# A change to a kernel

A Trainium2 kernel in raw Bass. Each change is traced through the code before it is run; then its result is given, and at the end why.

## The inputs

From the reference program:

~~~python
D_MODEL = 1024
BATCH = 1
SEQ = 256
DEPTH = 2
GRID_W = 64
CTX_LEN = 256
N_HEADS = 8
N_KV_HEADS = 2
HEAD_DIM = 128
Q_PER_KV = N_HEADS // N_KV_HEADS
ROPE_THETA = 10000.0
Q_BLOCK = 128
GLA_HEADS = 4
GLA_DK = D_MODEL // 2 // GLA_HEADS
GLA_DV = D_MODEL // GLA_HEADS
GLA_RANK = 16
GLA_TAU = 16.0
GLA_CHUNK = 64
CONV_CH = D_MODEL
CONV_WIDTH = 31
D_FF = -(-8 * D_MODEL // (3 * 256)) * 256
ALPHA = (2.0 * DEPTH) ** 0.25
BETA = (8.0 * DEPTH) ** -0.25
NORM_EPS = 1e-6
ATT_Q = N_HEADS * HEAD_DIM
ATT_KV = N_KV_HEADS * HEAD_DIM
GLA_K = GLA_HEADS * GLA_DK
GLA_V = GLA_HEADS * GLA_DV
N_BRANCH = 3
MEM_SPLITS = (ATT_KV, ATT_KV, GLA_K, GLA_V, 2 * GLA_RANK)
REST_SPLITS = (ATT_Q, GLA_K, GLA_V, 2 * CONV_CH, N_BRANCH * D_MODEL)
MEM_COLS = sum(MEM_SPLITS)
IN_COLS = MEM_COLS + sum(REST_SPLITS)
HEAD_DIM_2 = 64
FOX_HEADS = 4
NSA_HEADS = 8
NSA_KV_GROUPS = 2
DIL_HEADS = 4
MIX_WIDTH = (FOX_HEADS + NSA_HEADS + DIL_HEADS) * HEAD_DIM_2
ROPE_THETA_2 = 500000.0
def setup_inputs(seed=0):
    out = dict(first_inputs(seed))
    for name, value in second_inputs(seed + 1).items():
        if name != "x":
            out[name + "_2"] = value
    return out
def setup_inputs(seed=0):
    import zlib
    import numpy as np
    out = dict(_drawn_inputs(seed))
    spreads = {}
    factors = {'ctx': 3.836,
     'c_ctx': 3.323,
     'b_ada': 3.673,
     'q_norm': 39.428,
     'k_norm': 42.207,
     'gla_w_a2': 8.0,
     'gla_b_a': 5.391,
     'gla_norm': 60.843,
     'conv_b_dw': 8.0,
     'conv_ln_g': 31.841,
     'conv_ln_b': 28.435,
     'b_nsa_gate_2': 8.0,
     'cmp_pos_k_2': 4.086,
     'conv_b_2': 4.732}
    for name, (base, spread) in spreads.items():
        noise = np.random.default_rng([zlib.crc32(name.encode()), seed]).standard_normal(out[name].shape)
        drawn = base * np.exp(spread * noise) if base else spread * noise
        out[name] = jnp.asarray(drawn.astype(out[name].dtype))
    for name, factor in factors.items():
        out[name] = (out[name] * factor).astype(out[name].dtype)
    return out
~~~

## The kernel

This version passes the check below. Parts that the changes do not touch are left out, as marked.

~~~python
from contextlib import ExitStack
import numpy as np
import concourse.bass as bass
from concourse import mybir
ALU = mybir.AluOpType
ACT = mybir.ActivationFunctionType
AXX = mybir.AxisListType.X
F32 = mybir.dt.float32
F32R = mybir.dt.float32r
BF16 = mybir.dt.bfloat16
I32 = mybir.dt.int32
P = 128
DEPTH = 2
# ... lines 14 to 33 left out
class Signal:
    def __init__(self, sem, step=1):
        self.sem, self.step, self.n, self.at, self.final = sem, step, 0, {}, False
    def up(self, *label):
        self.n += self.step
        self.at[label] = self.n
        return self.sem, self.step
    def also(self, *label):
        self.at[label] = self.n
    def to(self, *label):
        return self.sem, (self.at[label] if self.final else self.at.get(label, 1))
class Waits:
    def __init__(self, engine):
        self.engine, self.reached = engine, {}
    def wait_ge(self, sem, value):
        if self.reached.get(sem, 0) < value:
            self.reached[sem] = value
            self.engine.wait_ge(sem, value)
# ... lines 52 to 67 left out
def of(t, at=0, n=512):
    if len(t.shape) == 3:
        return lambda k, c: t[:, k, c]
    return lambda k, c: t[:, at + n * k + c.start:at + n * k + c.stop]
def among(*tiles):
    return lambda k, c: tiles[k][:, c]
def program(nc, A, out):
    with ExitStack() as ctx:
        def sb(name, shape, dt=F32):
            return ctx.enter_context(nc.sbuf_tensor(name, shape, dt))
# ... lines 78 to 88 left out
        CM = sb("CM", [P, 8, P])
# ... lines 90 to 93 left out
        HTR = over("HTR", [P, 8, 512], at_ht)
        HTH = over("HTH", [P, 8, 512], at_z)
        ZR = over("ZR", [P, 7168], at_z)
# ... lines 97 to 101 left out
        ARR = over("ARR", [P, 20480], at_ar)
        ROPE = sb("ROPE", [P, 2, 256])
# ... lines 104 to 112 left out
        banks = [ctx.enter_context(nc.psum_tensor(f"PS{i}", [P, 512], F32))[:, :] for i in range(8)]
        ONES, M1024, M256, M128, IDENT, R1, R2, _ = (CM[:, i, :] for i in range(8))
        EPS_COL = COL[:, NCOL:NCOL + 1]
        XA, CA, BOTH = slice(0, 256), slice(256, 512), slice(0, 512)
        X = XA
# ... lines 118 to 123 left out
        def view(a, n, m, src=None):
            return (AR if src is None else src)[:, a:a + n * m].rearrange("p (k n) -> p k n", k=n)
# ... lines 126 to 133 left out
        p_block, p_ada, p_norm, p_gla, p_att, p_mix = (
            signal(n) for n in ("pe_block", "pe_ada", "pe_norm", "pe_gla", "pe_att", "pe_mix"))
        a_upper, a_ada, a_norm, a_gla, a_att, a_merge, a_ffn, a_mix = (
            signal(n) for n in ("act_upper", "act_ada", "act_norm", "act_gla", "act_att", "act_merge", "act_ffn",
                                "act_mix"))
        d_ada, d_norm, d_gla, d_att, d_conv, d_merge, d_ffn, d_mix = (
# ... lines 140 to 144 left out
        bank_of, stage_block = {}, {}
        def ps(*label):
            return banks[bank_of.get(label, 0)]
# ... lines 148 to 159 left out
        ATB = [view(19456 + 512 * i, 2, 256) for i in range(2)]
# ... lines 161 to 177 left out
        SQ = [AR[:, 17408 + 512 * i:17920 + 512 * i] for i in range(6)]
        MXC, NMC, DEN, REC = (SM[:, 64 + 16 * i:80 + 16 * i] for i in range(4))
# ... lines 180 to 187 left out
        HN = (of(HTH2), of(HTR))
# ... lines 189 to 197 left out
        QK = view(0, 16, 256)
# ... lines 199 to 205 left out
        MIX = view(10240, 8, 256)
        PB = [AR[:, 12288 + 384 * i:12672 + 384 * i] for i in range(4)]
        PQ = [AR[:, 13824 + 384 * i:14208 + 384 * i] for i in range(4)]
# ... lines 209 to 211 left out
        TB = [AR[:, 17920 + 512 * i:18432 + 512 * i] for i in range(4)]
# ... lines 213 to 221 left out
        DQ, CQM = CBF[:, 512:896], CBF[:, 896:1024]
        LFT = SM[:, 272:296].rearrange("p (a t h) -> p a t h", a=3, t=2)
        MX, NMX, DN, RC = (SM[:, 32 + 48 * i:80 + 48 * i].rearrange("p (u q) -> p u q", q=2) for i in range(4))
# ... lines 225 to 242 stand in the diff
            qcols = cols_of(l)
            return ([("w_k", ct, KT[:, ct, :], BOTH, "k_norm") for ct in range(2)]
                    + [("w_q", ct, QT[:, ct, qcols], qcols, "q_norm") for ct in range(8)])
        def tensor(e):
            pe = Waits(e)
            turn, in_turn, held = [0], [6], {}
# ... lines 249 to 252 left out
            def take(*label, until):
                i = turn[0] % in_turn[0]
                turn[0] += 1
                return bank(i, *label, until=until)
            def bank(i, *label, until):
                if i in held:
                    pe.wait_ge(*held[i][0].to(*held[i][1:]))
                held[i] = until
                bank_of[label] = i
                return banks[i]
            def mm(out_, lhsT, rhs, start, stop):
                return e.matmul(out_, lhsT, rhs, start=start, stop=stop)
# ... lines 265 to 268 left out
            def load(src, width, split=True):
# ... lines 270 to 282 left out
            def project(name, l, ct, src, ready, cols, until, kt_total=8):
# ... lines 284 to 286 left out
                for k0 in range(0, kt_total, 8):
                    k = min(8, kt_total - k0)
                    n, up, low = load(A[name][l, ct, :, k0 * P:(k0 + k) * P], k * P)
                    for j in range(k):
                        kt = k0 + j
# ... lines 292 to 295 left out
                        last = mm(o, low[:, w], hi(kt, cols), False, kt == kt_total - 1)
# ... lines 297 to 299 left out
            def project_tok(name, l, g, tiles, width, per, src, ready, until):
                os_ = [take(name, l, g, t, until=until(t)) for t in tiles]
                hi, lo = src
                for q in range(8 // per):
                    n, up, low = load(A[name][l, g * (8 // per) + q, :, 0:per * width], per * width)
                    pe.wait_ge(*ready(per * q + per - 1))
                    for o, t in zip(os_, tiles):
                        o, x = o[:, 0:width], slice(t * P, t * P + P)
                        for j in range(per):
                            kt, w = per * q + j, slice(j * width, (j + 1) * width)
                            mm(o, hi(kt, x), up[:, w], kt == 0, False)
                            mm(o, lo(kt, x), up[:, w], False, False)
                            last = mm(o, hi(kt, x), low[:, w], False, kt == 7)
# ... lines 313 to 315 left out
            def ada_rows(a):
# ... lines 317 to 319 left out
                for q in range(4):
                    n, w, _ = load(A["w_ada"][l, 4 * g + q, :, :], 1024, False)
# ... lines 322 to 366 left out
            def gla_projections(l, ready):
# ... lines 368 to 370 left out
                n, up, low = load(A["w_glr"][l], 256)
# ... lines 372 to 414 left out
            def gla_outputs(l, seq, states):
# ... lines 416 to 459 left out
                def values(u):
# ... lines 461 to 482 left out
            def att_projections(l, ready):
                items = att_items(l)
                def raw(i):
                    name, ct, _, cols, _ = items[i]
# ... lines 487 to 498 left out
            def attend(l, who, q0, k0, nk):
                n = nk * P
                def weigh(u):
                    h, qt = u // 2, u % 2
                    o = take("score", l, who, u, until=(a_att, "exp", l, who, u))[:, 0:n]
                    pe.wait_ge(*d_att.to("rotated", l, 9))
                    pe.wait_ge(*a_att.to("v", l, 3))
                    mm(o, QT[:, h, q0 + qt * P:q0 + qt * P + P], KT[:, h // 4, k0:k0 + n], True, True).then_inc(
                        *p_att.up("score", l, who, u))
                def turn_over(u):
                    o = take("turn", l, who, u,
                             until=(d_att if u % 2 else a_att, "turned", l, who, u))
                    pe.wait_ge(*d_att.to("weighed", l, who, u))
                    for j in range(nk):
                        t = turned(o[:, j * P:j * P + P], SQ[u % 5][:, j * P:j * P + P], P)
                    t.then_inc(*p_att.up("turn", l, who, u))
                def values(u):
                    if u % 2 == 0:
                        return
                    h = u // 2
                    o = take("av", l, who, h, until=(a_att, "av", l, who, h))[:, 0:256]
                    pe.wait_ge(*a_att.to("turned", l, who, u - 1))
                    pe.wait_ge(*d_att.to("turned", l, who, u))
                    for j in range(nk):
                        t = mm(o, VT[:, k0 // P + j, (h // 4) * P:(h // 4) * P + P], PT[h % 3][:, j, :],
                               j == 0, j == nk - 1)
                    t.then_inc(*p_att.up("av", l, who, h))
# ... lines 526 to 557 left out
            for l in range(DEPTH):
                last = l == DEPTH - 1
# ... lines 560 to 611 left out
            def normed(nid, ready):
                o = take("rms", *nid, until=(a_norm, "rsd", *nid))[:, 0:256]
                for k in range(8):
                    pe.wait_ge(*a_norm.to("rsq", *nid, k))
                    t = mm(o, M1024, view({1: 14336, 2: 18432}[nid[1]], 8, 256)[:, k, :], k == 0, k == 7)
                t.then_inc(*p_norm.up("rms", *nid))
# ... lines 618 to 636 stand in the diff
                    pe.wait_ge(*d_mix.to("xw", l))
                    for c in range(4):
                        n, w, _ = load(A["w_cmp"][l, 4 * a + c], 1024, False)
# ... lines 640 to 643 left out
                        t.then_inc(*p_block.up(n))
                p_block.also("cmp", l)
            def compress_out(l):
# ... lines 647 to 651 left out
                t.then_inc(*p_mix.up("kcmp", l))
# ... lines 653 to 657 left out
                t.then_inc(*p_mix.up("vcmp", l))
            def compressed(l):
                for par in range(2):
                    rows = slice(64 * par, 64 * par + 64)
                    o = take("cscore", l, par, until=(d_mix, "pc", l, par))
                    pe.wait_ge(*a_mix.to("vcmp", l))
                    pe.wait_ge(*d_mix.to("rot", l, 7))
# ... lines 665 to 670 left out
                    t.then_inc(*p_mix.up("cscore", l, par))
            def compressed_over(l):
                for i in range(4):
                    o = take("pct", l, i, until=(a_mix, "pct", l, i))
                    pe.wait_ge(*d_mix.to("pcw", l))
                    for j in range(4):
# ... lines 677 to 683 stand in the diff
                    o = take("w2", l, u, until=(a_mix, "exp", l, u))
                    for i in (q, k):
                        sig, what = qk_ready(i)
                        pe.wait_ge(*sig.to(what, l, i))
                    mm(o[:, 0:384], IDB, DQ if kind == "dil" else MQ, True, False)
                    if kind == "fox":
# ... lines 690 to 694 left out
                    mm(o[:, 128:384], QK[r, q, 128:256], QK[r, k, 0:256], False, True).then_inc(
                        *p_mix.up("score", l, u))
                def turn_over(u):
                    o = take("t2", l, u, until=(d_mix if u % 2 else a_mix, "pb", l, u))
                    pe.wait_ge(*d_mix.to("weighed", l, u))
                    for d in (0, 128, 256):
                        t = turned(o[:, d:d + P], PQ[u % 4][:, d:d + P], P)
                    t.then_inc(*p_mix.up("turn", l, u))
# ... lines 703 to 711 stand in the diff
                        mm(o, VC, PCT[:, 2 * (o_ - 2) + par, :], True, False)
# ... lines 713 to 732 stand in the diff
                bm = bank(7, "mms", l, name, until=(a_mix, "sd", l, name))[:, 0:256]
                for ct in range(9):
                    if ct < 8:
                        project(name, l, ct, src, ready, X, (a_mix, "fsq", l, name, ct), kt_total)
                    if ct:
                        pe.wait_ge(*a_mix.to("fsq", l, name, ct - 1))
                        t = mm(bm, M1024, sq[:, ct - 1, :], ct == 1, ct == 8)
                t.then_inc(*p_mix.up("ms", l, name))
                in_turn[0] = 8
            in_turn[0] = 8
            ring("WH2")
# ... lines 744 to 751 stand in the diff
                    project("w_up", l, j, HN, h, X, (d_ffn, "conv", l, j))
                    project("w_up", l, j + NFF, HN, h, X, (d_ffn, "conv", l, j + NFF))
                mix_out(l, "w_down", FP2, lambda k: d_ffn.to("lo2", l, k), NFF, 14336)
        def scalar(e):
# ... lines 756 to 758 left out
            def uppers(n):
                while up_at[0] < min(n + 1, up_end[0]):
                    b = up_at[0]
                    up_at[0] += 1
                    _, width, name, j, before = blocks[b]
# ... lines 764 to 766 left out
                    if before is not None:
                        act.wait_ge(*p_block.to(before))
# ... lines 769 to 774 left out
            def product(*label):
                uppers(stage_block[label] + 2)
                act.wait_ge(*p_block.to(*label))
            def copy(out_, in_, f=ACT.Copy, bias=0.0, scale=1.0):
                return e.activation(out_, in_, f, bias=bias, scale=scale)
# ... lines 780 to 875 left out
            def gla_outputs(l, seq, states):
# ... lines 877 to 901 left out
                def values(u):
                    if u % 2:
                        h = u // 2
                        act.wait_ge(*g_ht.to(l))
                        act.wait_ge(*p_gla.to("value", l, seq, h))
                        copy(OG[:, 2 * h:2 * h + 2, c0:c0 + 256],
                             ps("value", l, seq, h).rearrange("p (k n) -> p k n", k=2)).then_inc(
                                 *a_gla.up("value", l, seq, h))
# ... lines 910 to 921 left out
            def att_projections(l):
                items = att_items(l)
                def raw(i):
                    name, ct, dst, cols, _ = items[i]
                    product(name, l, ct)
                    copy(dst, ps(name, l, ct)[:, 0:cols.stop]).then_inc(*a_att.up("raw", l, i))
# ... lines 928 to 942 left out
            def attend(l, who, q0, nk):
                n = nk * P
                def weigh(u):
                    c = slice(u, u + 1)
                    act.wait_ge(*d_att.to("max", l, who, u))
                    if u >= 5:
                        act.wait_ge(*p_att.to("turn", l, who, u - 5))
                    e.activation(SQ[u % 5][:, 0:n], ps("score", l, who, u)[:, 0:n], ACT.Exp, bias=NMC[:, c],
                                 scale=SCALE1, accum_out=DEN[:, c]).then_inc(*a_att.up("exp", l, who, u))
                def turn_over(u):
                    if u % 2 == 0:
                        h = u // 2
                        act.wait_ge(*p_att.to("turn", l, who, u))
                        if h >= 3:
                            act.wait_ge(*p_att.to("av", l, who, h - 3))
                        copy(PT[h % 3][:, 0:nk, 0:P], ps("turn", l, who, u)[:, 0:n].rearrange(
                            "p (k n) -> p k n", k=nk)).then_inc(*a_att.up("turned", l, who, u))
                def values(u):
                    if u % 2:
                        h = u // 2
                        act.wait_ge(*p_att.to("av", l, who, h))
                        copy(QT[:, h, q0:q0 + 256], ps("av", l, who, h)[:, 0:256]).then_inc(
                            *a_att.up("av", l, who, h))
# ... lines 966 to 1061 left out
            for l in range(DEPTH):
                last = l == DEPTH - 1
# ... lines 1064 to 1117 left out
            def normed(nid):
                l, i = nid
                for k in range(8):
# ... lines 1121 to 1124 left out
                    copy(view({1: 14336, 2: 18432}[i], 8, 256)[:, k, :], XT[:, k, X], ACT.Square).then_inc(
                        *a_norm.up("rsq", *nid, k))
                act.wait_ge(*p_norm.to("rms", *nid))
                root(RS[:, 0, 0:256], ps("rms", *nid)[:, 0:256],
                     d_norm.to("mul", "p", 1, 2, 7) if nid == (0, 1) else
                     d_mix.to("xt", *((l - 1, "w_down") if i == 1 else (l, "w_mix")), 7)).then_inc(
                         *a_norm.up("rsd", *nid))
                for k in range(8):
                    act.wait_ge(*d_norm.to("nmul", *nid, k))
                    copy(HN[0](k, X), HT[:, k, X]).then_inc(*a_norm.up("nhi", *nid, k))
            def projections2(l):
# ... lines 1136 to 1141 left out
                product("w_t0", l, 0)
# ... lines 1143 to 1145 left out
                act.wait_ge(*d_mix.to("t1", l, 1))
                copy(LFT[:, 1], LFT[:, 0], ACT.Abs).then_inc(*a_mix.up("lf1", l))
                act.wait_ge(*a_mix.to("lf1", l))
# ... lines 1149 to 1160 stand in the diff
                    for j in range(2):
                        copy(HID[:, a, j, :], ps("hid", l, a, j)[:, 0:30], ACT.Gelu_apprx_tanh).then_inc(
                            *a_mix.up("hid", l, a, j))
            def compress_out(l):
                act.wait_ge(*p_mix.to("kcmp", l))
# ... lines 1166 to 1168 left out
                act.wait_ge(*p_mix.to("vcmp", l))
                copy(VC, ps("vcmp", l)[0:15, 0:128]).then_inc(*a_mix.up("vcmp", l))
            def compressed(l):
                flat = PC.rearrange("p u q n -> p (u q) n")
                act.wait_ge(*d_mix.to("pcs", l))
                copy(flat, flat, ACT.Exp, scale=SCALE2).then_inc(*a_mix.up("pce", l))
            def compressed_over(l):
                for i in range(4):
                    act.wait_ge(*p_mix.to("pct", l, i))
                    copy(PCT[:, 2 * i:2 * i + 2, :], ps("pct", l, i)[0:15, :].rearrange("p (u n) -> p u n", u=2)).then_inc(
                        *a_mix.up("pct", l, i))
            def attention2(l):
                def weigh(u):
                    act.wait_ge(*d_mix.to("max", l, u))
                    if u >= 4:
                        act.wait_ge(*p_mix.to("turn", l, u - 4))
                    for qt, w in HALVES:
                        t = e.activation(PQ[u % 4][:, w], ps("w2", l, u)[:, w], ACT.Exp, bias=NMX[:, u, qt:qt + 1],
                                         scale=SCALE2, accum_out=DN[:, u, qt:qt + 1])
                    t.then_inc(*a_mix.up("exp", l, u))
                def turn_over(u):
                    if u % 2 == 0:
                        act.wait_ge(*p_mix.to("turn", l, u))
                        if u >= 4:
# ... lines 1193 to 1222 stand in the diff
                root(RS[:, 0, 0:256], ps("mms", l, name)[:, 0:256],
                     d_norm.to("nmul", l, 1 if name == "w_mix" else 2, 7)).then_inc(*a_mix.up("sd", l, name))
            def ffn2(l):
                def one(j):
                    product("w_up", l, j)
# ... lines 1228 to 1232 left out
                for j in range(NFF + 1):
# ... lines 1234 to 1238 left out
                    if j:
                        act.wait_ge(*d_ffn.to("ff2", l, j - 1))
                        copy(FP2[0](j - 1, X), FFV[:, j - 1, :]).then_inc(*a_ffn.up("hi2", l, j - 1))
            act.wait_ge(*p_block.to("w_ff_down", 1, 7))
            phase(4)
            for l in range(DEPTH):
# ... lines 1245 to 1254 stand in the diff
                mix_out(l, "w_down", 14336)
        def conv_tile(j):
            return TB[(j // NFF + 2 * (j % NFF)) % 4][:, 0:256]
        def vector(e):
            dve = Waits(e)
            ada_at = [0, 0, 0]
            def tt(out_, a, b, op):
                return e.tensor_tensor(out_, a, b, op)
# ... lines 1263 to 1268 left out
            def ada_mod(a):
# ... lines 1270 to 1273 left out
                tt(m, ps("ada_turn", a)[:, 0:8].rearrange("p (c n) -> p c n", n=2), bc(COL[:, c:c + 4], 2, 2),
                   ALU.add).then_inc(*d_ada.up("mod", a))
                if g // 2 in (1, 4):
                    dve.wait_ge(*d_ada.to("mod", a))
                    ts(m, m, 1.0, None, ALU.add).then_inc(*d_ada.up("one", a))
# ... lines 1279 to 1326 left out
            def gla_outputs(l, seq, states):
# ... lines 1328 to 1380 left out
                def grams(u):
# ... lines 1382 to 1384 left out
                    dst = ATB[h % 2][:, tile, tile * P:tile * P + P]
# ... lines 1386 to 1405 left out
            def att_projections(l):
                items = att_items(l)
                def norm(i):
                    _, _, dst, cols, g = items[i]
# ... lines 1410 to 1414 left out
                def rotate(i):
                    dst = items[i][2][:, 0:256]
                    tmp = SQ[3 + i % 3][:, 0:256]
# ... lines 1418 to 1423 left out
            def attend(l, who, nk):
                n = nk * P
                def weigh(u):
                    c = slice(u, u + 1)
                    dve.wait_ge(*p_att.to("score", l, who, u))
                    e.tensor_reduce(MXC[:, c], ps("score", l, who, u)[:, 0:n], AXX, ALU.max).then_inc(
                        *d_att.up("rmax", l, who, u))
                    dve.wait_ge(*d_att.to("rmax", l, who, u))
                    ts(NMC[:, c], MXC[:, c], -SCALE1, None, ALU.mult).then_inc(*d_att.up("max", l, who, u))
                def scale(u):
                    c = slice(u, u + 1)
                    pq = SQ[u % 5][:, 0:n]
                    dve.wait_ge(*a_att.to("exp", l, who, u))
                    e.reciprocal(REC[:, c], DEN[:, c]).then_inc(*d_att.up("rec", l, who, u))
                    dve.wait_ge(*d_att.to("rec", l, who, u))
                    ts(pq, pq, REC[:, c], None, ALU.mult).then_inc(*d_att.up("weighed", l, who, u))
                def turn_over(u):
                    if u % 2:
                        h = u // 2
                        dve.wait_ge(*p_att.to("turn", l, who, u))
                        if h >= 3:
                            dve.wait_ge(*p_att.to("av", l, who, h - 3))
                        e.tensor_copy(PT[h % 3][:, 0:nk, P:2 * P], ps("turn", l, who, u)[:, 0:n].rearrange(
                            "p (k n) -> p k n", k=nk)).then_inc(*d_att.up("turned", l, who, u))
# ... lines 1448 to 1602 left out
            for l in range(DEPTH):
                last = l == DEPTH - 1
# ... lines 1605 to 1650 left out
            def normed(nid, name):
# ... lines 1652 to 1654 left out
                e.reciprocal(r, r).then_inc(*d_norm.up("rrstd", *nid))
                dve.wait_ge(*d_norm.to("rrstd", *nid))
                for k in range(9):
                    if k < 8:
                        stt(HT[:, k, X], XT[:, k, X], col(name, l, k), r, ALU.mult, ALU.mult).then_inc(
                            *d_norm.up("nmul", *nid, k))
                    if k:
                        dve.wait_ge(*a_norm.to("nhi", *nid, k - 1))
                        tt(HN[1](k - 1, X), HT[:, k - 1, X], HN[0](k - 1, X), ALU.subtract).then_inc(
                            *d_norm.up("nlo", *nid, k - 1))
            def projections2(l):
                for t in range(2):
                    b = ps("w_t1", l, 0, t)
                    dve.wait_ge(*a_mix.to("v1", l, t))
                    tt(LFT[:, 0, t, :], b[:, 256:260], BFG[:, l, :], ALU.add)
# ... lines 1670 to 1682 stand in the diff
                for a, tile in ((0, 8), (1, 11)):
                    for g in range(2):
                        src = QK[64 * g:64 * g + 64, tile, :]
# ... lines 1686 to 1695 left out
            def compressed(l):
                m, d, r = CM_
                for par in range(2):
                    src = ps("cscore", l, par)[:, 0:128].rearrange("p (u q n) -> p u q n", u=4, q=2)[:, :, :, 0:15]
                    pc = PC.rearrange("p (u two) q n -> p two u q n", two=2)[:, par]
                    dve.wait_ge(*p_mix.to("cscore", l, par))
                    e.tensor_copy(pc, src).then_inc(*d_mix.up("pc", l, par))
# ... lines 1703 to 1707 left out
                tt(flat, flat, bc(fm, 2, 15), ALU.subtract).then_inc(*d_mix.up("pcs", l))
# ... lines 1709 to 1711 left out
                e.tensor_reduce(fd, flat, AXX, ALU.add).then_inc(*d_mix.up("pcd", l))
# ... lines 1713 to 1721 left out
                t.then_inc(*d_mix.up("pcg", l))
                dve.wait_ge(*d_mix.to("pcg", l))
# ... lines 1724 to 1731 stand in the diff
                        t = e.tensor_reduce(MX[:, u, qt:qt + 1], b[:, w], AXX, ALU.max)
# ... lines 1733 to 1748 stand in the diff
                        dve.wait_ge(*d_mix.to("rec", l, u))
                        tt(RC[:, u, :], RC[:, u, :], GQ[:, :, 3 * h + br], ALU.mult).then_inc(*d_mix.up("rec", l, u))
                    dve.wait_ge(*d_mix.to("rec", l, u))
                    for qt, w in HALVES:
                        t = ts(pq[:, w], pq[:, w], RC[:, u, qt:qt + 1], None, ALU.mult)
                    t.then_inc(*d_mix.up("weighed", l, u))
                def turn_over(u):
                    if u % 2:
                        dve.wait_ge(*p_mix.to("turn", l, u))
# ... lines 1758 to 1770 stand in the diff
                e.reciprocal(r, r).then_inc(*d_mix.up("frstd", l, name))
                dve.wait_ge(*d_mix.to("frstd", l, name))
                for k in range(9):
                    if k < 8:
                        stt(F2[:, k, :], F2[:, k, :], col(norm, l, k), r, ALU.mult, ALU.mult).then_inc(
                            *d_mix.up("fn", l, name, k))
                    if k:
                        dve.wait_ge(*d_mix.to("fn", l, name, k - 1))
                        tt(XT[:, k - 1, X], XT[:, k - 1, X], F2[:, k - 1, :], ALU.add).then_inc(
                            *d_mix.up("xt", l, name, k - 1))
            def ffn2(l):
                def one(j):
                    tp, b = conv_tile(j), ps("w_up", l, j)
                    dve.wait_ge(*a_ffn.to("conv", l, j))
                    stt(tp[:, 1:256], b[:, 0:255], CVW[:, 44 + j:45 + j], tp[:, 1:256], ALU.mult, ALU.add).then_inc(
                        *d_ffn.up("tap1", l, j))
                    dve.wait_ge(*d_ffn.to("tap1", l, j))
                    stt(tp[:, 2:256], b[:, 0:254], CVW[:, j:j + 1], tp[:, 2:256], ALU.mult, ALU.add).then_inc(
                        *d_ffn.up("conv", l, j))
                for j in range(NFF + 1):
# ... lines 1791 to 1793 left out
                    if j:
                        dve.wait_ge(*a_ffn.to("hi2", l, j - 1))
                        tt(FP2[1](j - 1, X), FFV[:, j - 1, :], FP2[0](j - 1, X), ALU.subtract).then_inc(
# ... lines 1797 to 1799 left out
                        dve.wait_ge(*d_ffn.to("conv", l, j + NFF))
                        tt(FFV[:, j, :], conv_tile(j), conv_tile(j + NFF), ALU.mult).then_inc(*d_ffn.up("ff2", l, j))
            dve.wait_ge(*cg_in.to(1))
# ... lines 1803 to 1813 stand in the diff
                mix_out(l, "w_down", "ffn_post_norm_2")
        def gpsimd(e):
            pool = Waits(e)
            low_at = [0]
            def lowers(n):
                while low_at[0] < n:
                    b = low_at[0]
                    low_at[0] += 1
                    _, width, name, j, _ = blocks[b]
# ... lines 1823 to 1826 left out
                    e.tensor_tensor(RINGL[:, i, 0:width], RING[:, i, 0:width], RINGS[name][:, j, 0:width],
                                    ALU.subtract).then_inc(*g_lower.up(b))
            pool.wait_ge(*const_in.to("all"))
            for l in range(DEPTH):
                lowers(stage_block["gla", l])
                pool.wait_ge(*p_block.to("w_qg", l, 3))
# ... lines 1833 to 1895 left out
def shape_constants():
# ... lines 1897 to 1913 left out
    for n, m in enumerate((64, 32, 16, 8, 4, 2, 1)):
        mid = (i // (2 * m)) * 2 * m + m
# ... lines 1916 to 1963 left out
def by_features(w):
    n, k, c = w.shape
    return np.ascontiguousarray(
        w.reshape(n, k // 128, 128, c // 128, 128).transpose(0, 3, 2, 1, 4)).reshape(n, c // 128, 128, k)
# ... lines 1968 to 1977 left out
def arrange(inp):
# ... lines 1979 to 2023 left out
    w2k, w2v = (inp[n].reshape(DEPTH, 2, 128, 64).transpose(0, 2, 1, 3) for n in ("cmp_w2_k_2", "cmp_w2_v_2"))
    a["w2"] = np.ascontiguousarray(np.concatenate([w2k, w2k, w2v], 3)).reshape(DEPTH, 128, 384)
    cg2 = shape_constants_2()
    pe_ = np.stack([inp["cmp_pos_k_2"], inp["cmp_pos_v_2"]], 1)
    cg2[:, 2320:2384] = pe_.reshape(DEPTH, 2, 16, 128).transpose(3, 0, 1, 2).reshape(128, 64)
    cg2[:, 416:464] = np.broadcast_to(inp["b_nsa_gate_2"].reshape(1, 48), (128, 48))
    cg2[:, 2400:2408] = np.broadcast_to(inp["b_forget_2"].reshape(1, 8), (128, 8))
# ... lines 2031 to 2037 stand in the diff
                                     ).reshape(DEPTH, 128, 132)
    return a
def kernel(**inputs):
# ... lines 2041 to 2043 left out
    arrays = {k + "_in": np.ascontiguousarray(v) for k, v in arrange(inp).items()}
# ... lines 2045 to 2053 left out
~~~

## The check

Each version is built for the chip and then run in the instruction-level simulator with its race detector on. The run must end, and the outputs must be finite and agree with the reference within bounds. A version can fail by a data race, a semaphore race, a deadlock, NaN or inf, wrong values, a read of memory that it has not written, or a refusal by the build. The simulator fills memory that was never written with NaN and refuses most reads of bytes that still belong to an earlier tile.

## Change 1, to the kernel above

~~~diff
--- before.py
+++ after.py
@@ -225,18 +225,23 @@
         CM_ = [SM[:, 224 + 16 * i:240 + 16 * i].rearrange("p (u q) -> p u q", q=2) for i in range(3)]
         F2 = view(12288, 8, 256)
         FFV = view(0, NFF, 256)
-        MP2 = (of(ARR, 14336, 256), of(ARR, 10240, 256))
+        MP2 = (of(ZR, 5120, 256), of(ARR, 10240, 256))
         FP2 = (of(ARR, 5632, 256), of(ARR, 0, 256))
         ONE = (True, True)
         UNITS = [("fox", h % 2, h // 2, 2 + h // 2, h // 2, h // 2, None, ONE) for h in range(4)]
         UNITS += [("dil", h % 2, 12 + h // 2, 14 + h // 2, 4 + h // 2, 6 + h // 2, None, ONE) for h in range(4)]
-        for i in range(4):
-            for g in range(2):
-                UNITS += [("sel", g, 4 + i, 9, 2, 2 + i, 1, (False, False)),
-                          ("win", g, 4 + i, 10, 3, 2 + i, 2, (False, True))]
+        UNITS += [("win", g, 4 + i, 10, 3, 2 + i, 2, ONE) for i in range(4) for g in range(2)]
+        UNITS += [("sel", g, 4 + i, 9, 2, 2 + i, 1, (False, True)) for i in range(4) for g in range(2)]
         HALVES = ((0, slice(0, 128)), (1, slice(128, 384)))
         ROTATED = {4, 5, 6, 7, 8, 9, 10, 12, 13, 14, 15}
-        GROUPS = ((0, 4), (4, 12), (12, 24))
+        FIRST_TILES = (0, 2, 1, 3)
+        TILE_AT = dict(enumerate((12, 14, 13, 15, 10, 4, 5, 8, 6, 11, 7, 9)))
+        MIX_AT = {14: 0, 17: 1, 20: 2, 23: 3}
+        MIX_ROWS = (0, 1, 6, 7)
+        HIDDEN_AT, COMPRESS_AT, SCORES_AT, TURNED_AT = 12, 13, 16, 18
+        ROUNDS2 = 28
+        def mix_bank(u):
+            return 7 if u >= 12 else 6 + UNITS[u][5] % 2
         def qk_ready(i):
             return (d_mix, "rot") if i in ROTATED else (a_mix, "raw")
         def att_items(l):
@@ -618,19 +623,60 @@
             def projections2(l, h):
                 project_tok("w_t1", l, 0, range(2), 284, 2, HN, h, lambda t: (d_mix, "t1", l, t))
                 project_tok("w_t0", l, 0, range(2), 512, 2, HN, h, lambda t: (a_mix, "t0", l, t))
-                for i in range(17):
-                    if i < 16:
-                        project("w_in2", l, i, HN, h, X, (a_mix, "raw", l, i))
-                    if i and i - 1 in ROTATED:
-                        o = take("rot2", l, i - 1, until=(d_mix, "rots", l, i - 1))[:, 0:256]
-                        pe.wait_ge(*a_mix.to("raw", l, i - 1))
-                        mm(o, R2, QK[:, i - 1, :], True, True).then_inc(*p_mix.up("rot", l, i - 1))
-                    if i == 3:
+                for i in FIRST_TILES:
+                    tile2(l, i, h)
+                    if i == 1:
                         o = take("forget", l, until=(a_mix, "ct8", l))
                         pe.wait_ge(*d_mix.to("lf", l))
                         mm(o[0:4, 0:128], LFT[:, 2, 0, :], TRI, True, True)
                         mm(o[0:4, 128:256], LFT[:, 2, 0, :], ONES, True, False)
                         mm(o[0:4, 128:256], LFT[:, 2, 1, :], TRI, False, True).then_inc(*p_mix.up("forget", l))
+            def tile2(l, i, h):
+                project("w_in2", l, i, HN, h, X, (a_mix, "raw", l, i))
+            def rotate2(l, i):
+                o = take("rot2", l, i, until=(d_mix, "rots", l, i))[:, 0:256]
+                pe.wait_ge(*a_mix.to("raw", l, i))
+                mm(o, R2, QK[:, i, :], True, True).then_inc(*p_mix.up("rot", l, i))
+            def mix_rows(l, n):
+                kt = MIX_ROWS[n]
+                if n == 0:
+                    for i in range(4):
+                        bank(3 + i, "w_mix", l, i, until=(a_mix, "fsq", l, "w_mix", 2 * i + 1))
+                b, up, low = load(A["w_mix_k"][l, n], 1024)
+                pe.wait_ge(*d_mix.to("mp", l, kt))
+                for ct in range(8):
+                    o, w = banks[3 + ct // 2][:, 256 * (ct % 2):256 * (ct % 2) + 256], slice(ct * P, ct * P + P)
+                    mm(o, up[:, w], MP2[0](kt, X), n == 0 and ct % 2 == 0, False)
+                    mm(o, up[:, w], MP2[1](kt, X), False, False)
+                    t = mm(o, low[:, w], MP2[0](kt, X), False, False)
+                t.then_inc(*p_block.up(b))
+                stage_block["w_mix_k", l, n] = b
+            def mix_rest(l):
+                sq = view(18432, 8, 256)
+                bm = bank(7, "mms", l, "w_mix", until=(a_mix, "sd", l, "w_mix"))[:, 0:256]
+                for ct in range(9):
+                    if ct < 8:
+                        if ct % 2 == 0:
+                            b, up, low = load(A["w_mix_c"][l, ct // 2], 1024)
+                        o = banks[3 + ct // 2][:, 256 * (ct % 2):256 * (ct % 2) + 256]
+                        for j in range(4):
+                            w = slice((4 * (ct % 2) + j) * P, (4 * (ct % 2) + j + 1) * P)
+                            pe.wait_ge(*d_mix.to("mp", l, 2 + j))
+                            mm(o, up[:, w], MP2[0](2 + j, X), False, False)
+                            mm(o, up[:, w], MP2[1](2 + j, X), False, False)
+                            t = mm(o, low[:, w], MP2[0](2 + j, X), False, j == 3 and ct % 2 == 1)
+                        if ct % 2:
+                            t.then_inc(*p_block.up(b))
+                            p_block.also("w_mix", l, ct)
+                            stage_block["w_mix", l, ct] = b
+                        else:
+                            t.then_inc(*p_mix.up("w_mix", l, ct))
+                            stage_block["w_mix", l, ct] = b
+                    if ct:
+                        pe.wait_ge(*a_mix.to("fsq", l, "w_mix", ct - 1))
+                        t = mm(bm, M1024, sq[:, ct - 1, :], ct == 1, ct == 8)
+                t.then_inc(*p_mix.up("ms", l, "w_mix"))
+                in_turn[0] = 8
             def compress_hidden(l):
                 for a in range(2):
                     o = [take("hid", l, a, j, until=(a_mix, "hid", l, a, j)) for j in range(2)]
@@ -677,7 +723,7 @@
                         u, qt = 2 * i + j // 2, j % 2
                         t = turned(o[0:15, j * P:j * P + P], PC[:, u, qt, :], P)
                     t.then_inc(*p_mix.up("pct", l, i))
-            def attention2(l):
+            def attention2(l, h):
                 def weigh(u):
                     kind, par, q, k, v, o_, br, _ = UNITS[u]
                     r = slice(64 * par, 64 * par + 64)
@@ -703,9 +749,9 @@
                 def values(u):
                     kind, par, q, k, v, o_, br, (first, last) = UNITS[u]
                     pt = PB[u % 4]
-                    if par == 0 and kind != "win":
-                        bank(6 + o_ % 2, "mix", l, o_, until=(a_mix, "mix", l, o_))
-                    o = banks[6 + o_ % 2][:, 256 * par:256 * par + 256]
+                    if par == 0:
+                        bank(mix_bank(u), "mix", l, u, until=(d_mix if kind == "sel" else a_mix, "mix", l, u + 1))
+                    o = banks[mix_bank(u)][:, 256 * par:256 * par + 256]
                     pe.wait_ge(*(d_mix if u % 2 else a_mix).to("pb", l, u))
                     if kind == "sel":
                         pe.wait_ge(*a_mix.to("pct", l, 3))
@@ -713,20 +759,28 @@
                     mm(o, VX[:, 0, v, :], pt[:, 0:256], first, False)
                     mm(o[:, 128:256], VX[:, 1, v, :], pt[:, 256:384], False, last).then_inc(*p_mix.up("value", l, u))
                 in_turn[0] = 6
-                steps = [weigh, lambda u: None, lambda u: None, turn_over, values]
-                for i in range(24 + len(steps) - 1):
-                    if i == 1:
+                for i in range(ROUNDS2):
+                    if i < 24:
+                        weigh(i)
+                    if i - 1 in TILE_AT and TILE_AT[i - 1] in ROTATED:
+                        rotate2(l, TILE_AT[i - 1])
+                    if i in TILE_AT:
+                        tile2(l, TILE_AT[i], h)
+                    if i == HIDDEN_AT:
                         compress_hidden(l)
-                    if i == 3:
+                    if i == COMPRESS_AT:
                         compress_out(l)
-                    if i == 5:
+                        in_turn[0] = 3
+                    if i == SCORES_AT:
                         compressed(l)
-                    if i == 8:
+                    if i == TURNED_AT:
                         compressed_over(l)
-                    for n, f in enumerate(steps):
-                        if 0 <= i - n < 24:
-                            f(i - n)
-                in_turn[0] = 8
+                    if i in MIX_AT:
+                        mix_rows(l, MIX_AT[i])
+                    if 0 <= i - 3 < 24:
+                        turn_over(i - 3)
+                    if 0 <= i - 4 < 24:
+                        values(i - 4)
             def mix_out(l, name, src, ready, kt_total, at):
                 sq = view(at, 8, 256)
                 in_turn[0] = 7
@@ -744,8 +798,8 @@
             for l in range(DEPTH):
                 normed((l, 1), None)
                 projections2(l, lambda k: d_norm.to("nlo", l, 1, k))
-                attention2(l)
-                mix_out(l, "w_mix", MP2, lambda k: d_mix.to("mp", l, k), 8, 18432)
+                attention2(l, lambda k: d_norm.to("nlo", l, 1, k))
+                mix_rest(l)
                 normed((l, 2), None)
                 for j in range(NFF):
                     h = lambda k: d_norm.to("nlo", l, 2, k)
@@ -1149,12 +1203,14 @@
                 copy(LFT[:, 1], LFT[:, 1], ACT.Exp, scale=-1.0).then_inc(*a_mix.up("lf2", l))
                 act.wait_ge(*a_mix.to("lf2", l))
                 copy(LFT[:, 1], LFT[:, 1], ACT.Ln, bias=1.0).then_inc(*a_mix.up("lf3", l))
-                for i in range(16):
-                    product("w_in2", l, i)
-                    copy(QK[:, i, :], ps("w_in2", l, i)[:, 0:256]).then_inc(*a_mix.up("raw", l, i))
-                    if i == 3:
+                for i in FIRST_TILES:
+                    tile2(l, i)
+                    if i == 1:
                         act.wait_ge(*p_mix.to("forget", l))
                         copy(CT8, ps("forget", l)[0:4, 0:256], scale=-8.0).then_inc(*a_mix.up("ct8", l))
+            def tile2(l, i):
+                product("w_in2", l, i)
+                copy(QK[:, i, :], ps("w_in2", l, i)[:, 0:256]).then_inc(*a_mix.up("raw", l, i))
             def compress_hidden(l):
                 act.wait_ge(*p_block.to("cmp", l))
                 for a in range(2):
@@ -1193,30 +1249,48 @@
                             act.wait_ge(*p_mix.to("value", l, u - 4))
                         copy(PB[u % 4], ps("t2", l, u)[:, 0:384]).then_inc(*a_mix.up("pb", l, u))
                 def values(u):
-                    kind, par, q, k, v, o_, br, (first, last) = UNITS[u]
-                    if last and par:
-                        b = banks[6 + o_ % 2]
+                    kind, par, q, k, v, o_, br, _ = UNITS[u]
+                    if par and kind != "sel":
+                        b = banks[mix_bank(u)]
                         act.wait_ge(*p_mix.to("value", l, u))
                         copy(MIX[0:64, o_, :], b[0:64, 0:256])
-                        copy(MIX[64:128, o_, :], b[64:128, 256:512]).then_inc(*a_mix.up("mix", l, o_))
-                steps = [weigh, lambda u: None, lambda u: None, turn_over, values]
-                for i in range(24 + len(steps) - 1):
-                    if i == 1:
+                        copy(MIX[64:128, o_, :], b[64:128, 256:512]).then_inc(*a_mix.up("mix", l, u))
+                def upper(u):
+                    kind, par, q, k, v, o_, br, _ = UNITS[u]
+                    if par and kind != "win":
+                        act.wait_ge(*(d_mix if kind == "sel" else a_mix).to("mix", l, u))
+                        copy(MP2[0](o_, X), MIX[:, o_, :]).then_inc(*a_mix.up("mp", l, o_))
+                for i in range(ROUNDS2 + 1):
+                    if i < 24:
+                        weigh(i)
+                    if i in TILE_AT:
+                        tile2(l, TILE_AT[i])
+                    if i == HIDDEN_AT:
                         compress_hidden(l)
-                    if i == 3:
+                    if i == COMPRESS_AT:
                         compress_out(l)
-                    if i == 5:
+                    if i == SCORES_AT:
                         compressed(l)
-                    if i == 8:
+                    if i == TURNED_AT:
                         compressed_over(l)
-                    for n, f in enumerate(steps):
-                        if 0 <= i - n < 24:
-                            f(i - n)
+                    if i in MIX_AT:
+                        uppers(stage_block["w_mix_k", l, MIX_AT[i]] + 2)
+                    if 0 <= i - 3 < 24:
+                        turn_over(i - 3)
+                    if 0 <= i - 4 < 24:
+                        values(i - 4)
+                    if 0 <= i - 5 < 24:
+                        upper(i - 5)
             def mix_out(l, name, at):
                 sq = view(at, 8, 256)
                 for ct in range(8):
-                    product(name, l, ct)
-                    b = ps(name, l, ct)[:, 0:256]
+                    if name == "w_mix":
+                        uppers(stage_block[name, l, ct] + 2)
+                        act.wait_ge(*(p_block if ct % 2 else p_mix).to(name, l, ct))
+                        b = banks[3 + ct // 2][:, 256 * (ct % 2):256 * (ct % 2) + 256]
+                    else:
+                        product(name, l, ct)
+                        b = ps(name, l, ct)[:, 0:256]
                     copy(F2[:, ct, :], b)
                     copy(sq[:, ct, :], b, ACT.Square).then_inc(*a_mix.up("fsq", l, name, ct))
                 act.wait_ge(*p_mix.to("ms", l, name))
@@ -1245,10 +1319,6 @@
                 normed((l, 1))
                 projections2(l)
                 attention2(l)
-                act.wait_ge(*d_mix.to("weighed", l, 23))
-                for k in range(8):
-                    act.wait_ge(*a_mix.to("mix", l, 5))
-                    copy(MP2[0](k, X), MIX[:, k, :]).then_inc(*a_mix.up("mp", l, k))
                 mix_out(l, "w_mix", 18432)
                 normed((l, 2))
                 ffn2(l)
@@ -1670,13 +1740,13 @@
                     tt(GQ[:, t, :], b[:, 260:284], BNG[:, l, :], ALU.add).then_inc(*d_mix.up("t1", l, t))
                 dve.wait_ge(*a_mix.to("lf3", l))
                 stt(LFT[:, 2], LFT[:, 0], 0.0, LFT[:, 1], ALU.min, ALU.subtract).then_inc(*d_mix.up("lf", l))
-                for n, i in enumerate(sorted(ROTATED)):
-                    dst, tmp = QK[:, i, :], TB[n % 2][:, 0:256]
-                    dve.wait_ge(*p_mix.to("rot", l, i))
-                    tt(tmp, ps("rot2", l, i)[:, 0:256], ROPE[:, 1, :], ALU.mult).then_inc(*d_mix.up("rots", l, i))
-                    tt(dst, dst, ROPE[:, 0, :], ALU.mult).then_inc(*d_mix.up("cos", l, i))
-                    dve.wait_ge(*d_mix.to("cos", l, i))
-                    tt(dst, dst, tmp, ALU.add).then_inc(*d_mix.up("rot", l, i))
+            def rotate2(l, i):
+                dst, tmp = QK[:, i, :], TB[i % 2][:, 0:256]
+                dve.wait_ge(*p_mix.to("rot", l, i))
+                tt(tmp, ps("rot2", l, i)[:, 0:256], ROPE[:, 1, :], ALU.mult).then_inc(*d_mix.up("rots", l, i))
+                tt(dst, dst, ROPE[:, 0, :], ALU.mult).then_inc(*d_mix.up("cos", l, i))
+                dve.wait_ge(*d_mix.to("cos", l, i))
+                tt(dst, dst, tmp, ALU.add).then_inc(*d_mix.up("rot", l, i))
             def compress_windows(l):
                 dve.wait_ge(*a_mix.to("raw", l, 11))
                 dve.wait_ge(*d_mix.to("rot", l, 8))
@@ -1724,8 +1794,6 @@
                 tt(flat, flat, bc(fr, 2, 15), ALU.mult).then_inc(*d_mix.up("pcw", l))
             def attention2(l):
                 def weigh(u):
-                    kind = UNITS[u][0]
-                    pq = PQ[u % 4]
                     b = ps("w2", l, u)
                     dve.wait_ge(*p_mix.to("score", l, u))
                     for qt, w in HALVES:
@@ -1733,16 +1801,16 @@
                     t.then_inc(*d_mix.up("rmax", l, u))
                     dve.wait_ge(*d_mix.to("rmax", l, u))
                     ts(NMX[:, u, :], MX[:, u, :], -SCALE2, None, ALU.mult).then_inc(*d_mix.up("max", l, u))
+                def scale(u):
+                    kind, par, q, k, v, o, br, _ = UNITS[u]
+                    pq = PQ[u % 4]
+                    dve.wait_ge(*a_mix.to("exp", l, u))
                     if kind == "dil":
-                        dve.wait_ge(*a_mix.to("exp", l, u))
                         for qt, w in HALVES:
                             t = e.scalar_tensor_tensor(out=pq[:, w], in0=pq[:, w], scalar=1.0, in1=CNT[:, w],
                                                        op0=ALU.mult, op1=ALU.mult, accum_out=DN[:, u, qt:qt + 1])
                         t.then_inc(*d_mix.up("counted", l, u))
-                def scale(u):
-                    kind, par, q, k, v, o, br, _ = UNITS[u]
-                    pq = PQ[u % 4]
-                    dve.wait_ge(*(d_mix.to("counted", l, u) if kind == "dil" else a_mix.to("exp", l, u)))
+                        dve.wait_ge(*d_mix.to("counted", l, u))
                     e.reciprocal(RC[:, u, :], DN[:, u, :]).then_inc(*d_mix.up("rec", l, u))
                     if br is not None:
                         h = 4 * par + (o - 2)
@@ -1758,13 +1826,36 @@
                         if u >= 4:
                             dve.wait_ge(*p_mix.to("value", l, u - 4))
                         e.tensor_copy(PB[u % 4], ps("t2", l, u)[:, 0:384]).then_inc(*d_mix.up("pb", l, u))
-                steps = [weigh, scale, lambda u: None, turn_over]
-                for i in range(24 + len(steps) - 1):
-                    if i == 5:
+                def values(u):
+                    kind, par, q, k, v, o_, br, _ = UNITS[u]
+                    if par and kind == "sel":
+                        b = banks[mix_bank(u)]
+                        dve.wait_ge(*p_mix.to("value", l, u))
+                        tt(MIX[0:64, o_, :], MIX[0:64, o_, :], b[0:64, 0:256], ALU.add)
+                        tt(MIX[64:128, o_, :], MIX[64:128, o_, :], b[64:128, 256:512], ALU.add).then_inc(
+                            *d_mix.up("mix", l, u))
+                def lower(u):
+                    kind, par, q, k, v, o_, br, _ = UNITS[u]
+                    if par and kind != "win":
+                        dve.wait_ge(*a_mix.to("mp", l, o_))
+                        tt(MP2[1](o_, X), MIX[:, o_, :], MP2[0](o_, X), ALU.subtract).then_inc(*d_mix.up("mp", l, o_))
+                for i in range(ROUNDS2 + 1):
+                    if i < 24:
+                        weigh(i)
+                    if 0 <= i - 1 < 24:
+                        scale(i - 1)
+                    if i - 1 in TILE_AT and TILE_AT[i - 1] in ROTATED:
+                        rotate2(l, TILE_AT[i - 1])
+                    if i == HIDDEN_AT - 2:
+                        compress_windows(l)
+                    if i == SCORES_AT:
                         compressed(l)
-                    for n, f in enumerate(steps):
-                        if 0 <= i - n < 24:
-                            f(i - n)
+                    if 0 <= i - 3 < 24:
+                        turn_over(i - 3)
+                    if 0 <= i - 4 < 24:
+                        values(i - 4)
+                    if 0 <= i - 5 < 24:
+                        lower(i - 5)
             def mix_out(l, name, norm):
                 r = RS[:, 0, 0:256]
                 dve.wait_ge(*a_mix.to("sd", l, name))
@@ -1803,11 +1894,7 @@
             for l in range(DEPTH):
                 normed((l, 1), "attn_pre_norm_2")
                 projections2(l)
-                compress_windows(l)
                 attention2(l)
-                for k in range(8):
-                    dve.wait_ge(*a_mix.to("mp", l, k))
-                    tt(MP2[1](k, X), MIX[:, k, :], MP2[0](k, X), ALU.subtract).then_inc(*d_mix.up("mp", l, k))
                 mix_out(l, "w_mix", "attn_post_norm_2")
                 normed((l, 2), "ffn_pre_norm_2")
                 ffn2(l)
@@ -2031,7 +2118,10 @@
     a["cg2"] = cg2
     wo = inp["w_out_2"]
     mid = wo[:, 256:768].reshape(DEPTH, 2, 4, 64, 1024).transpose(0, 2, 1, 3, 4).reshape(DEPTH, 512, 1024)
-    a["w_mix"] = by_features(np.concatenate([wo[:, 0:256], mid, wo[:, 768:1024]], 1))
+    rows = np.concatenate([wo[:, 0:256], mid, wo[:, 768:1024]], 1).reshape(DEPTH, 8, 128, 1024)
+    a["w_mix_k"] = np.ascontiguousarray(rows[:, [0, 1, 6, 7]])
+    a["w_mix_c"] = np.ascontiguousarray(rows[:, 2:6].reshape(DEPTH, 4, 128, 4, 2, 128).transpose(0, 3, 2, 4, 1, 5)
+                                        ).reshape(DEPTH, 4, 128, 1024)
     a["w_up"] = by_features(inp["w_up_2"])
     a["w_down"] = by_features(inp["w_down_2"])
     a["cvw2"] = np.ascontiguousarray(inp["conv_w_2"].reshape(DEPTH, 3, 44, 128).transpose(0, 3, 1, 2)
~~~

### Trace

1. Hunks in order.
- Tables: `MP2[0]` moves to `ZR` columns 5120–7167. `UNITS` becomes fox 0–3, dil 4–7, win 8–15, sel 16–23. Adds `TILE_AT`, `MIX_AT`, `mix_bank`.
- PE projections: only tiles 0, 2, 1, 3 come first. New `tile2`, `rotate2`, `mix_rows`, `mix_rest` (banks 3–6, with bank 7 for `mms`).
- PE attention: 28 rounds, `in_turn` 6 and then 3, separate mix results for win and sel.
- ACT: tiles inside the rounds, `upper`, and a `mix_out` that reads halves of banks 3–6.
- DVE: `rotate2` with `TB[i % 2]`, dil counting in `scale`, sel added into `MIX`, `lower`.
- Removed: the trailing hi/lo loops and the `weighed 23` wait.
- Host: `w_mix_k` and `w_mix_c` replace `w_mix`.

2. Are tiles ready before their score? Rounds 0–11 project 12, 14, 13, 15, 10, 4, 5, 8, 6, 11, 7, 9, each rotated one round later. Unit 4 (tiles 12, 14) scores in round 4; 14 rotates in round 2. Unit 6 (13, 15) scores in round 6; 15 rotates in round 4. Unit 8 (4, 10) scores in round 8; 4 rotates in round 6. Unit 14 (7, 10) scores in round 14; 7 rotates in round 11. Unit 16 needs 9, rotated in round 12. The first four tiles complete the sixteen. `compressed` waits for `rot 7`, whose count follows 4, 5 and 6. `compress_windows` in DVE round 10 follows tile 11 (ACT round 9) and rotation 8 (DVE round 8). Order holds.

3. Rotation scratch: tiles 12 and 14 both use `TB[0]` now. Can the second write overtake the first add? Between them DVE runs `weigh(2)`, which waits for its own `rmax` count on `d_mix`, above the earlier `rot` increment. The add reads `tmp` after a `cos` wait, whose count is above `rots`. Both close. Whether unseen scratch shares `TB` is in left-out lines.

4. Mix buffers. `MP2[0]` ends at 5120 + 8·256 = 7168, the width of `ZR`. Other tenants of those columns are in left-out lines. It no longer covers `PQ` (13824–15359), so dropping the `weighed 23` wait opens nothing there. `MP2[1]` at 10240 lies on `MIX` itself; `lower(u)` waits for `a_mix "mp"`, after ACT has read that slice, and subtracts in place at equal offsets.
Does the sel addition see the win part? Unit 17 adds to o=2 written by ACT at unit 9; PE waited for `a_mix mix 9` through bank 6 before round 14's `mix_rows`, hence before `value 17`. For o=5, unit 16's `bank(7, ...)` waited for mix 15, before `value 23`. Ordered transitively.

5. Banks 6 and 7. Pairs (0,1), (4,5), (8,9) take bank 6; (2,3), (6,7), (10,11) take bank 7; from unit 12 all take 7. Pair (8,9) ends in round 13. In round 14 `bank(3 + i, ...)` for i=3 waits for its held `mix 9`, raised by ACT round 13. Unit 12 (round 16) waits for mix 11 (ACT round 15). Unit 18 (round 22) waits for DVE mix 17 (round 21). Each awaited event comes from an earlier round: no cycle. Readers of these banks wait for the par=1 value, so both halves are finished before a read.

6. Three-bank turns. In round 16 PE takes w2(16), cscore 0, cscore 1, t2(13). The last reuses w2(16)'s bank and waits for exp 16; ACT needs max 16, which DVE computes at the start of round 16, and turn 12, done in round 15. In round 17 w2(17) waits for `pc 0`, produced by DVE `compressed`. In round 18 the fourth pct waits for the first copy, raised by ACT before it waits for the fourth. No cycle.

7. Accumulation in `mix_rows`. For n=0, ct=0 in bank 3, `start` is true: the Trainium skill's page on PSUM says this clears the written bits of the whole bank, not data. For ct=1, `start` is false and its 256 columns have clear bits, so they are overwritten. Rows 1, 6, 7 and then 2–5 add. In sel, `VC` starts and the two `VX` matmuls add; par=1's start clears bits only after par=0 is complete. Sums are right.

8. Host layout. `rows[:, [0, 1, 6, 7]]` matches `MIX_ROWS`. In `w_mix_c` the transpose gives pair, partition, ct parity, kt, column; `(4 * (ct % 2) + j) * P` indexes that. `mid` orders feature rows as i and then group, equal to o=2+i with par=g. Correct.

9. Block staging. ACT round 14 calls `uppers(b0 + 2)`, round 17 `b1 + 2`, round 23 `b3 + 2`, which covers the first two `w_mix_c` blocks. The look-ahead equals that of `product`, and the preceding blocks complete in earlier PE rounds. `before` is formed in left-out lines; no printed wait closes a loop.

10. `mix_rest` against ACT `mix_out`. For ct=0, PE ends columns 0–255 of bank 3 with `t.then_inc(*p_mix.up("w_mix", l, ct))`. ACT waits with `act.wait_ge(*(p_block if ct % 2 else p_mix).to(name, l, ct))`, then runs `copy(F2[:, ct, :], b)` and the Square, both reading `banks[3 + ct // 2]`, which is bank 3.
What does PE do meanwhile? At ct=0 `if ct:` is false. At ct=1 there is no new `load`; `pe.wait_ge(*d_mix.to("mp", l, 2 + j))` was already reached at ct=0, so `Waits` emits nothing. Twelve matmuls then write bank 3, columns 256–511. The only wait on ACT, `a_mix.to("fsq", l, "w_mix", ct - 1)`, stands after those matmuls. Taking a new holder through `bank()` does not occur either; the banks were claimed in round 14.

11. Do disjoint columns excuse it? The page on PSUM says a TensorE write and a ScalarE read in one bank and 32-partition quadrant collide even at disjoint columns, and asks for ordering by bank and quadrant. Both accesses span all 128 partitions. ACT's reads become ready exactly as PE begins ct=1, unless ACT is late. The same repeats for ct=2/3 in bank 4, ct=4/5 in bank 5, ct=6/7 in bank 6, in both layers. Odd ct are read while PE is in the next bank or bank 7, so only the even halves are exposed.

12. Weighing. Tile order, buffers, addition of branches, layout and turns hold on the printed lines. The fault found is the unordered PE write and ACT read in one PSUM bank at ct=0 and ct=1, first met in layer 0 after the rounds. The byte ranges are disjoint, so a detector that looks only at bytes would let it by; that, and the unseen tenants of `ZR`, are the remaining doubts. A PSUM bank conflict is forecast.

Verdict before the run: it fails with a data race (chance of passing: 35 in 100).

### Result

The version failed with a data race.

~~~text
PsumBankConflict: PSUM bank conflict (core 0): Activation READ(PS3) and the earlier PE WRITE(PS3) both use PSUM bank 3, partitions 0-31, and nothing orders them: the earlier instruction is PE instruction #11169 and engine Activation is only synchronized with PE instructions through #11166.
Prior Instruction I-12825 :  PE Matmult out=[dt.float32@PS3_set+256:[[512, 128], [1, 256]]] in=[dt.float32r@ZR_52_set+5632:[[7168, 128], [1, 256]], dt.float32r@RINGL_49_set+512:[[6144, 128], [1, 128]]] start_tensor_calc=False stop_tensor_calc=False tile_size=(128, 128) tile_position=(0, 0) 
Current Instruction I-20656 : ACT Activation wait:S[pe_mix]>=93 out=[dt.float32@AR_set+12288:[[20480, 128], [1, 256]]] in=[dt.float32@PS3_set:[[512, 128], [1, 256]], 0, 1, 0] func=ActivationFunctionType.Copy 
~~~

## Trying a fix

Steps 10 and 11 found this fault: PE #11169 is the third matmul of ct=1, on PS3+256, while ACT, released by pe_mix>=93, copies ct=0. ACT must await each pair's odd-half count; PE raises it before needing the even half's `fsq`.

~~~diff
--- before.py
+++ after.py
@@ -1287,5 +1287,5 @@
                     if name == "w_mix":
                         uppers(stage_block[name, l, ct] + 2)
-                        act.wait_ge(*(p_block if ct % 2 else p_mix).to(name, l, ct))
+                        act.wait_ge(*p_block.to(name, l, ct | 1))
                         b = banks[3 + ct // 2][:, 256 * (ct % 2):256 * (ct % 2) + 256]
                     else:
~~~

Each of banks 3 to 6 is now read only after its twelve odd-half matmuls. No wait cycle arises: PE raises `w_mix` 1 before it waits for `fsq` 0, and the later pairs repeat this. The even-half `p_mix` counts stay, in PE order and without a waiter of their own. Remaining doubt lies in tenants of `ZR`, left-out staging and layer 1, which the first stop may have hidden; a pass is likelier. Chance of passing: 82 in 100.

The patched version passed the check.

The run confirms the changed wait: ACT now reads each bank after both halves are written, in both layers, and no staging or `ZR` fault appeared in the simulator; the patched version was not run on a chip. The fault is cured with no more order than the bank rule needs. For the bank rule alone, a PE wait for the even half's `fsq` before the odd-half matmuls would also order the two accesses; that variant was not run. What is given up is ACT's read of an even half beside the odd-half matmuls. The even-half `p_mix` increments are now waited for by nothing on their own account and could go.

## Why change 1 failed

The rule, from the message and the Trainium skill's page on PSUM, is that two engines may not touch one bank and quadrant unordered, even at disjoint columns.

Before change 1, `mix_out` sent each `w_mix` tile through `project` with its own `until` on `fsq`, over seven banks in turn, so no two tiles were packed into halves of one bank.

A chip would be harmed when the accesses overlap: that page measures `PSUM_COLLISION` and wrong reads for this pair.

The trace in hindsight. The forecast was right. Step 10 decided it, and step 11 supplied the bank rule and rightly limited the exposure to even tiles.

A clause of step 2 is false: it has each of the twelve tiles rotated one round later, but tile 11 is not in `ROTATED` and is only projected, so `compress_windows` waits for its `raw`. Nothing rested on that clause.

Step 12's doubt about "a detector that looks only at bytes" is settled: the message compares bank and partitions. The other `ZR` tenants of step 4, the `TB` scratch of step 3 and `before` of step 9 rested on left-out lines; the patched version keeps those parts and met no failure there in the simulator.

To carry over. When two output tiles are packed into halves of one PSUM bank, check that the reader of the first half is ordered against the matmuls into the second, by bank and quadrant rather than by columns.
